# Two-layer trunk with modulated convolution mixers and routed expert passes

A Trainium2 kernel in Tile, and a series of changes to it. Each change is traced through the code, then its result is given.

Each of two layers runs a convolution mixer, a layer norm and a mixture of 32 experts, with the 512 tokens kept in `X` as four row blocks. The experts are handled in 14 passes: one-hot matmuls gather tokens, the weights stream through a six-slot `ring` fed by `pump` and `done`, and `combine` scatters a pass's weighted products back into `X` during the next pass. Tokens past an expert's fixed slots go through `beyond()`, a run-time conditional with counted loops. Working tiles share 21 `w2` slots, 4 `w4` slots, 4 `ws` slots and eight PSUM banks split over tags "a", "b" and "c". The framework derives semaphores from tile accesses, and a tile's slot is free again after its last reader.

## The inputs

The reference program's inputs, by name, type and shape:

~~~text
x: float32 [1, 512, 1024]
c: float32 [1, 1024]
ada_w: float32 [2, 1024, 6144]
ada_b: float32 [2, 6144]
a_w_in: float32 [1, 1024, 2048]
a_b_in: float32 [1, 2048]
a_w_dw: float32 [1, 31, 1024]
a_b_dw: float32 [1, 1024]
a_ln_g: float32 [1, 1024]
a_ln_b: float32 [1, 1024]
a_w_out: float32 [1, 1024, 1024]
a_b_out: float32 [1, 1024]
b_w_in: float32 [1, 1024, 3072]
b_w_dw: float32 [1, 3, 1024]
b_w_out: float32 [1, 1024, 1024]
mix_ln_g: float32 [2, 1024]
mix_ln_b: float32 [2, 1024]
ffn_ln_g: float32 [2, 1024]
ffn_ln_b: float32 [2, 1024]
r_w_group: float32 [2, 1024, 4]
r_b_group: float32 [2, 4]
r_w_expert: float32 [2, 1024, 32]
r_b_expert: float32 [2, 32]
e_w_gate: float32 [2, 32, 1024, 512]
e_w_up: float32 [2, 32, 1024, 512]
e_w_down: float32 [2, 32, 512, 1024]
~~~

## The kernel

This version passes the check below. Parts that the changes do not touch are left out, as marked.

~~~python
from collections import deque
from contextlib import ExitStack
from itertools import zip_longest
import concourse.bass as bass
import concourse.tile as tile
from concourse import mybir
from concourse._compat import with_exitstack
F32 = mybir.dt.float32
F32R = mybir.dt.float32r
BF = mybir.dt.bfloat16
I32 = mybir.dt.int32
AF = mybir.ActivationFunctionType
OP = mybir.AluOpType
AX = mybir.AxisListType
ET = mybir.EngineType
D = 1024
SEQ = 512
KD = 8
NQ = 4
DEPTH = 2
NE = 32
NG = 4
CAP = 64
TAPS = 31
ALPHA = (2.0 * DEPTH) ** 0.25
EPS = 1e-5
RING = 6
NW2 = 21
LAST = 4
BIG = 1e30
FAR = 4096.0
PASSES = ((2, 2), (1, 1, 1, 1), (4,), (2, 2), (3, 1), (2, 2), (3, 1), (2, 1, 1), (2, 2), (3, 1), (2, 2), (3, 1),
          (2, 2), (1, 1, 1, 1))
NP = len(PASSES)
SLOTS = [n for p in PASSES for n in p]
FIRST = [sum(len(p) for p in PASSES[:g]) for g in range(NP)]
RANKS = [-2, -1] + [0] * (NE - 2)
for _r, _p in enumerate(sorted(range(2, NE), key=lambda p: (-SLOTS[p], p))):
    RANKS[_p] = _r
STEPS = (0, 1, 1, 1, 1, 1, 1, 0)
SHIFT = ((1, 1), (1, 3), (1, 5), (0, 0))
TAPS_PE = (0, 0, 0, 0, 0, 0, 0, 10)
TAPS_G = (12, 12, 12, 12, 12, 11, 11, 6)
@with_exitstack
def trunk_kernel(ctx: ExitStack, tc: tile.TileContext, x, c, ada_w, ada_b, a_w_in, a_b_in, a_w_dw, a_b_dw,
                 a_ln_g, a_ln_b, a_w_out, a_b_out, b_w_in, b_w_dw, b_w_out, mix_ln_g, mix_ln_b, ffn_ln_g,
                 ffn_ln_b, r_w_group, r_b_group, r_w_expert, r_b_expert, e_w_gate, e_w_up, e_w_down, out,
                 dbg=None, stop=None):
    nc = tc.nc
    sb = ctx.enter_context(tc.tile_pool(name="sb", bufs=1))
    pp = ctx.enter_context(tc.tile_pool(name="pp", bufs=1, space=bass.MemoryType.PSUM))
    ctx.enter_context(tc.manual_schedule())
    V, S, G, PE = nc.vector, nc.scalar, nc.gpsimd, nc.tensor
    def T(shape, dt, tag, bufs=1):
        return sb.tile(shape, dt, name=tag, tag=tag, bufs=bufs)
    def W(shape, dt=F32):
        return sb.tile(shape, dt, name="w2", tag="w2", bufs=NW2)
    def M(shape, dt=F32):
        return sb.tile(shape, dt, name="w4", tag="w4", bufs=4)
    PB = {"a": 4, "b": 2, "c": 2}
    def P(tag, shape=(128, 512)):
        return pp.tile(list(shape), F32, name="p" + tag, tag=tag, bufs=PB[tag])
    def bc(ap, shape):
        return ap.to_broadcast(shape)
    todo, have = deque(), deque()
    state = {"out": 0}
    ids = {}
    def pump(n=RING):
        while todo and state["out"] < n:
            have.append(todo.popleft()())
            state["out"] += 1
    def unit():
        return have.popleft()
    def done(n=1):
        state["out"] -= n
        pump()
    def R(shape):
        return sb.tile(shape, F32, name="ring", tag="ring", bufs=RING)
    def u_ada(i, r, kp):
        def f():
            t = R([128, 2, 2048])
            nc.sync.dma_start(t, ada_w[i, kp * 256:(kp + 1) * 256, r * 2048:(r + 1) * 2048]
                              .rearrange("(k p) n -> p k n", p=128))
            return t
        return f
    def u_ada1(i, v, kq):
        def f():
            t = R([128, 4, D])
            w = ada_w[i, kq * 512:(kq + 1) * 512, v * D:(v + 1) * D].rearrange("(k p) n -> p k n", p=128)
            for z in (slice(0, 3), slice(3, 4)) if kq else (slice(0, 4),):
                nc.sync.dma_start(t[:, z], w[:, z])
            return t
        return f
    def u_ain(q):
        def f():
            t = R([128, KD, 2, 256])
            for h in (1, 0):
                nc.sync.dma_start(t[:, :, h, :], a_w_in[0, :, h * D + q * 256:h * D + q * 256 + 256]
                                  .rearrange("(k p) n -> p k n", p=128))
            return t
        return f
    def u_bin(nb):
        def f():
            t = R([128, 3, KD, 128])
            for z, part in enumerate((1, 2, 0)):
                nc.sync.dma_start(t[:, z], b_w_in[0, :, part * D + nb * 128:part * D + nb * 128 + 128]
                                  .rearrange("(k p) n -> p k n", p=128))
            return t
        return f
    def u_out(w, h):
        def f():
            t = R([128, 4, D])
            nc.sync.dma_start(t, w[h * 512:(h + 1) * 512, :].rearrange("(k p) n -> p k n", p=128))
            return t
        return f
    def experts(i, g):
        if g == 0:
            return [slice(0, 1), slice(1, 2)]
        if (i, g) not in ids:
            ids[i, g] = [bass.ds(nc.values_load(ids[i][:1, p:p + 1], engines=[ET.SP], min_val=0, max_val=NE - 1), 1)
                         for p in range(FIRST[g], FIRST[g] + len(PASSES[g]))]
        return ids[i, g]
    def parts_of_pass(n):
        return [(s, z, h) for h in range(2) for z in range(2) for s in range(n)] + \
               [(s, 2, u) for u in range(2) for s in range(n)]
    def u_pass(i, g, j):
        def f():
            t = R([128, 2, 2048])
            for y, (s, z, h) in enumerate(parts_of_pass(len(PASSES[g]))[2 * j:2 * j + 2]):
                w = (e_w_gate, e_w_up, e_w_down)[z][i, experts(i, g)[s]]
                nc.sync.dma_start(t[:, y], w.rearrange("o (p h k) n -> h p (o k n)", h=2, k=2 if z == 2 else 4)[h])
            return t
        return f
    def u_last(i, d):
        def f():
            n = len(PASSES[-1])
            t = R([128, n, 2, 512])
            for s, e in enumerate(experts(i, NP - 1)):
                nc.sync.dma_start(t[:, s], e_w_down[i, e].rearrange("o (p h k) n -> h p (o k) n", h=2, k=2)
                                  [1][:, :, d * 512:(d + 1) * 512])
            return t
        return f
    def q_ada(i, r):
        return [u_ada(i, r, kp) for kp in range(4)]
    todo += [u_ada1(0, 1, 0), u_ada1(0, 1, 1), u_ain(0), u_ada1(0, 0, 0), u_ada1(0, 0, 1)]
    rest = deque(q_ada(0, 1) + [u_ada1(0, v, kq) for v in (4, 5) for kq in range(2)])
    for nb, n in enumerate(STEPS):
        todo += [u_ain(nb // 2)] if nb and nb % 2 == 0 else []
        todo += [rest.popleft() for _ in range(n)]
    for i in range(DEPTH):
        if i == 1:
            todo += [u_bin(nb) for nb in range(2)]
            for nb in range(2, KD):
                todo += [u_ada1(1, 1 + nb // 2, nb % 2), u_bin(nb)]
        else:
            todo += [rest.popleft()]
        todo += [u_out((a_w_out, b_w_out)[i][0], h) for h in range(2)]
        todo += list(rest) if i == 0 else []
        todo += [u_ada1(1, v, kq) for v in ((1, 0), (5,))[i] for kq in range(2)]
        for g in range(NP):
            n = len(PASSES[g])
            if g < NP - 1:
                todo += [u_pass(i, g, j) for j in range(3 * n)]
            else:
                todo += [u_pass(i, g, j) for j in range(5 * n // 2)] + [u_last(i, d) for d in range(2)]
    rows = [W([128, 128]) for _ in range(5)]
    RC = {}
    def prow(E, t, r, ap):
        n = ap.shape[0]
        E.dma_start(rows[t][r:r + n, :], ap)
        return r + n
    r = prow(nc.sync, 0, 0, c.rearrange("o (r p) -> (o r) p", p=128))
    prow(nc.sync, 0, r, ada_b.rearrange("l (r p) -> (l r) p", p=128))
    X = T([128, NQ, D], F32, "X")
    nc.sync.dma_start(X, x[0].rearrange("(q p) d -> p q d", p=128))
    pump(1)
    r = 0
    for name, ap in (("b_in", a_b_in), ("b_dw", a_b_dw), ("ln_g", a_ln_g), ("ln_b", a_ln_b), ("b_out", a_b_out),
                     ("mg", mix_ln_g), ("mb", mix_ln_b), ("fg", ffn_ln_g), ("fb", ffn_ln_b)):
        RC[name] = r
        r = prow(nc.sync, 1, r, ap.rearrange("l (r p) -> (l r) p", p=128))
        if name == "b_out":
            pump(2)
    n1 = r
    prow(nc.sync, 2, 0, a_w_dw[0, :16].rearrange("k (r p) -> (k r) p", p=128))
    prow(nc.sync, 3, 0, a_w_dw[0, 16:].rearrange("k (r p) -> (k r) p", p=128))
    prow(nc.sync, 4, 0, b_w_dw[0].rearrange("k (r p) -> (k r) p", p=128))
    pump()
    def half(q, h):
        return X[:, q, h * 512:(h + 1) * 512]
    def load_router(i):
        t = W([128, KD, NG + NE])
        S.dma_start(t[:, :, :NG], r_w_group[i].rearrange("(k p) n -> p k n", p=128))
        S.dma_start(t[:, :, NG:], r_w_expert[i].rearrange("(k p) n -> p k n", p=128))
        return t
    def fold_router(i, rw, aff, off):
        p = P("b")
        for k in range(KD):
            PE.matmul(p[:, :NG + NE], bc(off[:, k:k + 1], [128, 128]), rw[:, k, :], start=k == 0, stop=k == KD - 1)
        def finish():
            V.tensor_add(rb[:, i, :], rb[:, i, :], p[:, :NG + NE])
            V.tensor_mul(rw, rw, bc(aff[:, :, None], [128, KD, NG + NE]))
        return finish
    def by_rows(aff, off):
        p = P("b")
        t = W([8, 256])
        for z, a in enumerate((aff, off)):
            PE.transpose(p[:8, z * 128:(z + 1) * 128], a, ident)
        S.activation(t.rearrange("k (a z j) -> k z a j", z=2, j=8),
                     p[:8, :256].rearrange("k (z a j) -> k z a j", z=2, j=8), AF.Copy)
        r = T([128, 2, 8], F32, "aff8")
        for k in range(KD):
            nc.sync.dma_start(r[16 * k:16 * k + 16].rearrange("p z j -> p (z j)"),
                              t[k:k + 1, :].rearrange("o (a y) -> o a y", y=16))
        return r[:, 0], r[:, 1]
    IOTA = dict(allow_small_or_imprecise_dtypes=True)
    jp = W([128, 128], I32)
    G.iota(jp, pattern=[[1, 128]], base=0, channel_multiplier=-1)
    ident = T([128, 128], F32, "ident")
    V.tensor_scalar(ident, jp, 0.0, None, op0=OP.is_equal)
    before = T([128, 128], BF, "before")
    V.tensor_scalar(before, jp, 0.0, None, op0=OP.is_gt)
    ones_b = T([128, 128], BF, "ones_b")
    V.memset(ones_b, 1.0)
    mw = W([128, 128])
    V.memset(mw, 1.0 / D)
    ones = T([128, 32], F32, "ones")
    V.memset(ones, 1.0)
    few = T([128, 6], F32, "few")
    epst, warm, shb = few[:, 0:1], few[:, 1:2], few[:, 2:6]
    V.memset(epst, EPS)
    U = T([128, KD * SEQ], F32, "RC")
# ... lines 233 to 251 left out
    side = {}
    for kind in set(PASSES):
        if len(kind) > 1:
            t = side[kind] = T([128, len(kind)], F32, "side%d" % (len(side),))
            V.memset(t, 0.0)
            o = 0
            for s, n in enumerate(kind):
                for _ in range(n):
                    V.memset(t[o:o + 32, s:s + 1], 1.0)
# ... lines 261 to 269 left out
    def columns(t, n, dst):
        p = P("b")
        PE.transpose(p[:, :n], rows[t][:n, :], ident[:n, :n])
        S.activation(dst, p[:, :n], AF.Copy)
    def pcol(name, j, n=1):
        return colP[:, RC[name] + j:RC[name] + j + n]
# ... lines 276 to 281 left out
    class Ada:
        def __init__(self, i, v, tag, n=2):
            self.i, self.v, self.n, self.tag, self.k, self.p = i, v, n, tag, 0, None
# ... lines 285 to 297 left out
        def copy(self):
            self.s = W([128, 256 * self.n])
            S.activation(self.s, self.p, AF.Copy)
            return self
        def finish(self):
# ... lines 303 to 315 left out
        def __init__(self, i, v, tag, room):
            super().__init__(i, v, tag, 1)
            self.acc, self.s = room[:2], room[2][:, :256]
# ... lines 319 to 330 left out
        def copy(self):
            self.p = P(self.tag, (128, 256))
            for j in range(4):
                PE.matmul(self.p[32 * j:32 * j + 32, :], ones, self.acc[j // 2][:, j % 2 * 256:j % 2 * 256 + 256],
                          start=True, stop=True)
            S.activation(self.s, self.p, AF.Copy)
            return self
    class AdaP(AdaV):
        def __init__(self, i, v, tag, room):
            super().__init__(i, v, tag, room)
            self.z, self.w, self.at = room[3:], None, 0
        def step(self, n):
            for j in range(self.at, min(16, self.at + n)):
# ... lines 344 to 352 left out
                self.at = j + 1
    def mod(i, v):
        return mods[i][:, v * 8:v * 8 + 8]
    def affine(g, b, sc, sh):
        a = T([128, KD], F32, "affA", 2)
        o = T([128, KD], F32, "affB", 2)
        V.tensor_mul(a, g, sc)
        V.tensor_mul(o, b, sc)
        V.tensor_add(o, o, sh)
        return a, o
    def row(cols, scale=1.0, tag="b"):
        res = []
        for h in range(2):
            p = P(tag)
            for b in range(4):
                PE.transpose(p[:, b * 128:(b + 1) * 128], bc(cols[:, h * 4 + b:h * 4 + b + 1], [128, 128]), ident)
            res.append(W([128, 512]))
            S.activation(res[h], p, AF.Copy, scale=scale)
        return res
    def split(hi, lo, x, E=None):
        S.activation(hi, x, AF.Copy)
        (E or V).tensor_sub(lo, x, hi.bitcast(F32))
    def mm3(p, ah, al, bh, bl, start, stop):
        PE.matmul(p, ah, bh, start=start, stop=False)
        PE.matmul(p, ah, bl, start=False, stop=False)
        PE.matmul(p, al, bh, start=False, stop=stop)
    def spread(halves, then=None, between=None):
        st = T([128, 2, 6], F32, "bst", 2)
        for h in range(2):
# ... lines 382 to 390 left out
    def invert(mv):
        V.reciprocal(mv[:, 2:3], mv[:, 2:3])
        V.tensor_scalar(mv[:, 3:4], mv[:, 0:1], mv[:, 2:3], -1.0, op0=OP.mult, op1=OP.mult)
    def ln(q, then=None):
        mv = spread([half(q, 0), half(q, 1)], then)
        invert(mv)
        for h in range(2):
            if h:
                V.tensor_scalar(half(q, h), half(q, h), mv[:, 2:3], mv[:, 3:4], op0=OP.mult, op1=OP.add)
            else:
                S.activation(half(q, h), half(q, h), AF.Identity, bias=mv[:, 3:4], scale=mv[:, 2:3])
    def to_channels(q, a, o):
        res = []
        for h in range(2):
# ... lines 405 to 409 left out
            for b in range(4):
# ... lines 411 to 413 left out
                else:
                    V.tensor_scalar(t[:, b, :], p[:, b, :], a[:, k:k + 1], o[:, k:k + 1], op0=OP.mult, op1=OP.add)
            res.append(t)
        return res
    def scale_rows(q, a, o):
        for h in range(2):
            G.tensor_mul(half(q, h), half(q, h), a[h])
            G.tensor_add(half(q, h), half(q, h), o[h])
    class Out:
        def __init__(self, grow, inner):
            self.w, self.grow, self.ws, self.u, self.ready = [unit(), unit()], grow, {}, {}, -1
            self.inner = inner
        def fold(self, k):
            self.ws[k] = []
            for h in range(2):
                z = self.w[k // 4][:, k % 4, h * 512:(h + 1) * 512]
                if self.inner:
                    G.tensor_mul(z, z, self.grow[h])
                hi = W([128, 512], F32R)
                S.activation(hi, z, AF.Copy)
                self.ws[k].append((hi, W([128, 512], F32R), z))
        def low(self, k):
            self.ready = k
            for hi, lo, z in self.ws[k]:
                V.tensor_sub(lo, z, hi.bitcast(F32))
            if k % 4 == 3:
                done()
        def early(self, k, u):
            t = W([128, 512], F32R), W([128, 512], F32R)
            split(*t, u)
            self.u[k] = t
        def run(self, uT, pre, uh, ul, extra, turn, copies, logits, choose, fill, hook):
            def u(k):
                if k not in self.u:
                    pre(k)
                    S.activation(uh[:, k, :], uT[k // 2][:, k % 2, :], AF.Copy)
            def u_low(k):
                if k not in self.u:
                    V.tensor_sub(ul[:, k, :], uT[k // 2][:, k % 2, :], uh[:, k, :].bitcast(F32))
                    self.u[k] = uh[:, k, :], ul[:, k, :]
            def prod(k, q, halves=(0, 1)):
                qs = slice(q * 128, (q + 1) * 128)
                ukh, ukl = self.u[k]
                for h in halves:
                    mm3(acc[q, h], ukh[:, qs], ukl[:, qs], *self.ws[k][h][:2], start=k == 0, stop=k == KD - 1)
            last = range(KD - LAST, KD)
            u(0)
# ... lines 461 to 485 left out
            for q in range(NQ):
                if q < 3:
                    for k in last:
                        prod(k, q)
                    if q == 2:
                        turn(0)
                else:
                    for h in range(2):
                        for k in last:
                            prod(k, q, (h,))
                        if h == 0:
                            turn(1)
                for h in range(2):
                    t = acc[q, h]
                    if not self.inner:
                        t = W([128, 512])
                        V.tensor_mul(t, acc[q, h], self.grow[h])
                    V.scalar_tensor_tensor(half(q, h), half(q, h), ALPHA, t, op0=OP.mult, op1=OP.add)
                def then():
                    if q >= 2:
                        copies(q - 2)
                        hook("high", q - 1)
                ln(q, then)
                if q == 0:
                    hook("high", 0)
            turn(2)
            copies(2)
            logits(0)
            logits(1)
            hook("low", 0)
            if extra:
                side_ada.s = W([128, 256])
                side_ada.copy()
                done()
            turn(3)
            copies(3)
            hook("high", 3)
            hook("low", 1)
            logits(2)
            logits(3)
# ... lines 526 to 528 left out
    for k in range(KD):
# ... lines 530 to 532 left out
        if k % 2:
            S.activation(xT[k // 2][:, k % 2, :], p, AF.Copy)
        else:
            V.tensor_copy(xT[k // 2][:, k % 2, :], p)
    Ada(0, 1, "b", 1).step(2).copy().finish()
    hT = T([128, KD, SEQ], F32, "RB")
    for k in range(KD):
        if k % 3 == 2:
            S.activation(hT[:, k, :], xT[k // 2][:, k % 2, :], AF.Copy, scale=mod(0, 1)[:, k:k + 1])
        else:
            V.tensor_scalar(hT[:, k, :], xT[k // 2][:, k % 2, :], mod(0, 1)[:, k:k + 1], None, op0=OP.mult)
    def columns_of_taps():
        for t, n, dst in ((1, n1, colP), (2, 128, dwc[:, :128]), (3, 120, dwc[:, 128:]), (4, 24, dwb)):
            columns(t, n, dst)
    class Shift:
        def spread(self):
            self.c = W([128, KD, 32])
            V.tensor_copy(self.c, bc(mod(0, 0)[:, :, None], [128, KD, 32]))
        def step(self, w):
            p = P("b", (128, 128))
# ... lines 553 to 557 left out
            self.s = W([128, 128])
            S.activation(self.s, p, AF.Copy)
        def finish(self):
            q = P("b", (128, 128))
            PE.transpose(q, self.s, ident)
            V.tensor_add(shb.rearrange("p (h e) -> p h e", h=2),
                         q.rearrange("p (h e r) -> p h e r", h=2, r=32)[:, :, :, 0],
                         pcol("b_in", 0, 16).rearrange("p (h e) -> p h e", h=2)[:, :, :2])
    uT = [M([128, 2, SEQ]) for _ in range(4)]
    vt = [uT[k // 2][:, k % 2, :] for k in range(KD)]
    def conv(nb):
        u = ut[nb]
        def src(j):
            return u[:, j:j + SEQ], dwc[:, j * 8 + nb:j * 8 + nb + 1]
        ne, ng = TAPS_PE[nb], TAPS_G[nb]
        vp = W([128, 512])
        for j in range(ng):
            a, wj = src(j)
            z = W([128, 512]) if j else vp
            S.activation(z, a, AF.Copy, scale=wj)
            if j:
                G.tensor_add(vp, vp, z)
# ... lines 580 to 584 left out
        t = W([128, 512])
        for n, j in enumerate(range(ng + ne, TAPS)):
            a, wj = src(j)
            if n == 1 and nb >= 2:
                V.scalar_tensor_tensor(acc[n], a, wj, m0, op0=OP.mult, op1=OP.subtract)
            elif n < 2:
# ... lines 591 to 598 left out
    def build_diag(nb):
        diag[nb] = [W([128, 4, 128]) for _ in range(0, TAPS_PE[nb], 4)]
        for j in range(TAPS_PE[nb]):
            t = TAPS_G[nb] + j
            S.activation(diag[nb][j // 4][:, j % 4, :], ident, AF.Copy, scale=dwc[:, t * 8 + nb:t * 8 + nb + 1])
    def moments(k):
        sq = W([128, 512])
        S.activation(sq, vt[k], AF.Square)
        for z, src in enumerate((vt[k], sq)):
            for q in range(NQ):
                PE.matmul(pm[32 * q:32 * q + 32, z, :], mw[:, 32 * q:32 * q + 32], src[:, q * 128:(q + 1) * 128],
                          start=k == 0 and z == 0, stop=k == KD - 1 and z == 1)
    def gate(nb):
        pg, pa = pga[nb]
        b = shb if nb < 2 else pcol("b_in", 0, 16)
        sg = W([128, 512])
        S.activation(sg, pg, AF.Sigmoid, bias=b[:, 2 + nb:3 + nb] if nb < 2 else b[:, 8 + nb:9 + nb], scale=1.0)
        V.scalar_tensor_tensor(ut[nb][:, TAPS - 1:], pa, b[:, nb:nb + 1], sg, op0=OP.add, op1=OP.mult)
# ... lines 617 to 714 left out
    def add_bias(q):
        for h in range(2):
            G.tensor_add(half(q, h), half(q, h), gb[h])
# ... lines 718 to 730 left out
    for i in range(DEPTH):
        small = W([128, 512])
        def part(o, *shape):
            n = 1
            for d in shape:
                n *= d
            t = small[:, o:o + n]
            return t if len(shape) == 1 else t.rearrange("p (a b) -> p a b", a=shape[0])
# ... lines 739 to 741 left out
        O = T([128, NQ, NE], BF, "r_O")
# ... lines 743 to 746 left out
        def turn(q):
            hr[q] = [P("b", (128, 4, 128)) for _ in range(2)]
            for k in range(KD):
                PE.transpose(hr[q][k // 4][:, k % 4, :], X[:, q, k * 128:(k + 1) * 128], ident)
        def copies(q):
            for h in range(2):
                t = W([128, 4, 128])
                if h and q == NQ - 1:
                    V.tensor_copy(t, hr[q][h])
                else:
                    S.activation(t, hr[q][h], AF.Copy)
                hr[q][h] = t
        def logits(q):
            p = P("a")
            for k in range(KD):
                PE.matmul(p[:, :3 * (NG + NE)].rearrange("p (r n) -> p r n", r=3), hr[q][k // 4][:, k % 4, :],
                          bc(rw[:, k, None, :], [128, 3, NG + NE]), start=k == 0, stop=k == KD - 1)
            V.tensor_add(Lg[:, q, :], p[:, :NG], rb[:, i, :NG])
            V.tensor_add(Ew[:, q, :], p[:, NG:NG + NE], rb[:, i, NG:])
# ... lines 766 to 788 left out
        def by_group(t):
            return t.rearrange("p q (g e) -> p q g e", g=NG)
        def hook(what, q):
            qs = slice(q * 128, (q + 1) * 128)
            hi, lo, x = nh[:, :, qs], nl[:, :, qs], X[:, q, :].rearrange("p (n k) -> p k n", k=KD)
            if what == "high":
                S.activation(hi, x, AF.Copy)
            else:
                V.tensor_sub(lo, x, hi.bitcast(F32))
# ... lines 798 to 810 left out
        VW = W([128, 2, NQ, NE])
        V.scalar_tensor_tensor(VW[:, 0], pos[:, :, :NE], FAR, O, op0=OP.add, op1=OP.mult)
        V.tensor_scalar(VW[:, 0], VW[:, 0], -FAR, None, op0=OP.add)
        def hits(dst, e):
            V.tensor_tensor(dst, bc(slot[:, None, :dst.shape[2]], dst.shape), bc(e[:, :, None], dst.shape),
                            op=OP.is_equal)
# ... lines 817 to 827 left out
        def pair(Q, at, passes=(0, 1), t=None):
            t = t or [W([128, 2, 256], F32R) for _ in range(2)]
            for h in range(2):
                for j in passes:
                    onehot(t[h][:, :, j * 128:j * 128 + 128], 2 * Q + j, at[:, 2 * h:2 * h + 2])
            return t
        def oh(Q, q, j=None):
            r = ohs[Q][q // 2][:, q % 2, :]
            return r if j is None else r[:, j * 128:j * 128 + 128]
        def xe(Q, k, j=None):
            r = xes[Q][k // 4][:, k % 4, :]
            return r if j is None else r[:, j * 128:j * 128 + 128]
        def gather(Q, k0, n=2):
            if k0 == 0:
                xes.append([M([128, 4, 256]) for _ in range(2)])
            ps = [P("c", (128, 2, 256)) for _ in range(n // 2)]
            for part, src in enumerate((nh, nl)):
                for k in range(k0, k0 + n):
                    for q in range(NQ):
                        PE.matmul(ps[(k - k0) // 2][:, k % 2], src[:, k, q * 128:(q + 1) * 128], oh(Q, q),
                                  start=q == 0 and part == 0 and k % 2 == 0, stop=q == NQ - 1 and part == 1 and k % 2 == 1)
            affe, offe = maps
            for p in ps:
                k = k0
                S.activation(xe(Q, k), p[:, 0], AF.Identity, bias=offe[:, k:k + 1], scale=affe[:, k:k + 1])
                k = k0 + 1
                V.tensor_scalar(xe(Q, k), p[:, 1], affe[:, k:k + 1], offe[:, k:k + 1], op0=OP.mult, op1=OP.add)
                k0 += 2
# ... lines 856 to 868 left out
        hook("low", 2)
        def by_expert(z):
            p = P("a")
            for q in range(NQ):
                PE.transpose(p[:NE, q * 128:(q + 1) * 128], VW[:, z, q, :], ident)
            t = W([NE, 512])
            S.activation(t, p[:NE, :], AF.Copy)
            return t
        def by_place(t, tag):
            p = P("a", (128, NQ, 128))
            for q in range(NQ):
                PE.matmul(p[:, q, :NE], t[:, q * 128:(q + 1) * 128], perm, start=True, stop=True)
            d = T([128, NQ, NE], F32, tag)
            V.tensor_copy(d, p[:, :, :NE])
            return d
        def places(t):
            p = P("a", (128, NQ, 128))
            for q in range(NQ):
                PE.matmul(p[:, q, :NE], t[:, q * 128:(q + 1) * 128], perm, start=True, stop=True)
            n = W([128, NQ, NE])
            G.iota(n, pattern=[[128, NQ], [0, NE]], base=0, channel_multiplier=1, **IOTA)
            d = W([128, NQ, 4 * NE], F32R)
            z = d.rearrange("p q (e z) -> p q e z", z=4)
            V.tensor_copy(z[:, :, :, 0], p[:, :, :NE])
            V.tensor_sub(z[:, :, :, 1], p[:, :, :NE], z[:, :, :, 0].bitcast(F32))
            V.tensor_copy(z[:, :, :, 2], n)
            V.tensor_copy(z[:, :, :, 3], n)
            return d
# ... lines 897 to 933 left out
        def slots_of(ohq, e, kind, C=None):
            n = len(kind)
            p = P("c")
            for q in range(NQ):
                PE.matmul(p[:, :4 * n], ohq(q), Wd[:, q, 4 * e:4 * e + 4 * n], start=q == 0, stop=q == NQ - 1)
            w = T([128, 10], F32, "ws", 4)
            if n == 1:
                V.tensor_reduce(w[:, 8:9], p[:, :2], axis=AX.X, op=OP.add)
            else:
                V.scalar_tensor_tensor(w[:, :2 * n].rearrange("p (n z) -> p n z", z=2),
                                       p[:, :4 * n].rearrange("p (n z) -> p n z", z=4)[:, :, :2], 1.0,
                                       bc(side[kind][:, :, None], [128, n, 2]), op0=OP.mult, op1=OP.mult,
                                       accum_out=w[:, 8:9])
            V.tensor_copy(w[:, 9:10], p[:, 2:3])
            if C is None:
                C = W([128, 512], F32R)
            for q in range(NQ):
                V.tensor_scalar(C[:, q * 128:(q + 1) * 128], slot, 128.0 * q, w[:, 9:10], op0=OP.add, op1=OP.is_equal)
            return w[:, 8:9], C
        def add_out(q, d, p):
            V.tensor_add(half(q, d), half(q, d), p)
        def combine(pend, j):
            if pend is not None:
                C, ys = pend
                q, d = divmod(j, 2)
                p = P("b")
                for z in range(2):
                    PE.matmul(p, C[:, q * 128:(q + 1) * 128], ys[d][z], start=z == 0, stop=z == 1)
                add_out(q, d, p)
        def block(e, rest, eid, tiles):
            (C, yh, yl, oh), (xa, xb), ox, wt = tiles
            t = oh.rearrange("p (q c) -> p q c", q=NQ)
            for s in range(2):
                hits(t[:, :, s * CAP:(s + 1) * CAP], rest)
            w, _ = slots_of(lambda q: t[:, q, :], e, (4,), C)
            for h, xt in enumerate((xa, xb)):
                p = P("c")
                for q in range(NQ):
                    for z, src in enumerate((nh, nl)):
                        PE.matmul(p.rearrange("p (k n) -> p k n", n=128), t[:, q, :],
                                  src[:, 4 * h:4 * h + 4, q * 128:(q + 1) * 128], start=q == 0 and z == 0,
                                  stop=q == NQ - 1 and z == 1)
                S.activation(xt, p, AF.Copy)
                p = P("c", (128, 4, 128))
                for b in range(4):
# ... lines 979 to 984 left out
            for k in range(KD):
                for z, src in enumerate((e_w_gate, e_w_up)):
                    S.dma_start(wt[:, z, :], src[i, eid].rearrange("o (p k) n -> k p (o n)", k=KD)[k])
                for f in range(2):
# ... lines 989 to 997 left out
            for f in range(4):
                o = f % 2 * 128 + f // 2 * 64
                S.dma_start(wt.rearrange("p a b -> p (a b)"),
                            e_w_down[i, eid, f * 128:(f + 1) * 128, :].rearrange("o p n -> p (o n)"))
                for d in range(2):
                    PE.matmul(p[d * 64:d * 64 + 64, :], xb[:, o:o + 64], wt[:, d, :], start=f == 0, stop=f == 3)
            for d in range(2):
                z = slice(d * 64, d * 64 + 64)
                V.scalar_tensor_tensor(xa[z], p[z], w[z], GF[d][z], op0=OP.mult, op1=OP.mult)
            split(yh, yl, xa)
            for q in range(NQ):
# ... lines 1009 to 1014 left out
        def blocks(j):
            return nc.values_load(nbi[:1, j:j + 1], min_val=0, max_val=SEQ // CAP)
        def beyond():
            most = blocks(NE)
            with tc.If(most > 0):
                tiles = ([W([128, 512], F32R) for _ in range(4)], [W([128, 512]) for _ in range(2)],
                         [W([128, 4, 128]) for _ in range(2)], M([128, 2, 512]))
                for e in range(NE):
                    n = blocks(e)
                    with tc.If(n > 0):
                        eid = bass.ds(nc.values_load(ids[i][:1, e:e + 1], engines=[ET.Activation], min_val=0,
                                                     max_val=NE - 1), 1)
                        V.tensor_scalar(rest, Vd[:, :, e], float(CAP - 32 * SLOTS[e]), None, op0=OP.add)
                        with tc.For_i(0, n):
                            V.tensor_scalar(rest, rest, -float(CAP), None, op0=OP.add)
                            block(e, rest, eid, tiles)
        sums = {}
        def residual(q, tag):
            sums[q] = [P(tag), P(tag)]
            for d in range(2):
                PE.matmul(sums[q][d], ident, half(q, d), start=True, stop=False)
        pend = None
        for g, kind in enumerate(PASSES):
            Q, j = g // 2, g % 2
            ns = len(kind)
            wide = kind[0] if len(set(kind)) == 1 else 1
            cols, o = [], 0
            for s, n in enumerate(kind):
                for _ in range(n // wide):
                    cols.append((s, 32 * o, 32 * (o + wide)))
                    o += wide
            ohq = lambda q: oh(Q, q, j)
            tiles, free = [], 0
            def piece(y):
                while len(tiles) <= y // 2:
                    tiles.append(unit())
                return tiles[y // 2][:, y % 2].rearrange("p (k n) -> p k n", k=4)
            def release(y):
                nonlocal free
                while 2 * free + 2 <= y:
                    done()
                    free += 1
            pgu = [P("a"), P("a")]
            for t in range(2 * KD):
                z, k = t // 4 % 2, t // 8 * 4 + t % 4
                if t % 4 == 0:
                    w = [piece(t // 4 * ns + s) for s in range(ns)]
                for s, a, b in cols:
                    PE.matmul(pgu[z][a:b, :], xe(Q, k, j)[:, a:b],
                              w[s][:, t % 4, :], start=k == 0,
                              stop=k == KD - 1)
                if t % 4 == 3:
                    release((t // 4 + 1) * ns)
                if g == 1:
                    if t == 1:
                        arow, brow = row(pcol("mg", i * 8, 8), ALPHA), row(pcol("mb", i * 8, 8), ALPHA)
                        for q in range(NQ):
                            scale_rows(q, arow, brow)
                    if t in (3, 6):
                        gather(1, 0 if t == 3 else 2)
                    for item in {7: (0,), 9: (1, 2), 11: (3, 4), 13: (5, 6)}.get(t, ()):
                        combine(pend, item)
                elif t in (4, 8, 12):
                    combine(pend, t // 2 - 2)
                    combine(pend, t // 2 - 1)
                if g == 0:
                    if t in (1, 4):
                        gather(0, {1: 4, 4: 6}[t])
                    elif t == 6:
                        weigh()
                    elif t == 11:
                        counts()
                        ohs.append(pair(1, Vd))
                if i == 0 and g == NP - 1 and t == 1:
                    nxt_aff = affine(pcol("fg", 0, 8), pcol("fb", 0, 8), mod(1, 1), mod(1, 0))
                if i == DEPTH - 1 and g == NP - 1 and t == 13:
                    arow, brow = row(pcol("fg", i * 8, 8)), row(pcol("fb", i * 8, 8))
                if t == 12 and 0 < g < NP - 1:
                    ws, C = slots_of(ohq, FIRST[g], kind)
            hid = W([128, 512])
            S.activation(hid, pgu[0], AF.Silu)
            if g == NP - 1:
                S.activation(warm, epst, AF.Sqrt)
            V.tensor_mul(hid, hid, pgu[1])
            if g > 1:
                combine(pend, 6)
            combine(pend, 7)
            if g == NP - 1:
                beyond()
                ws, C = slots_of(ohq, FIRST[g], kind)
            def ahead(n):
                if 0 < Q < NP // 2 - 1:
                    gather(Q + 1, 4 * j + 2 * n)
                elif g == 1:
                    gather(1, 4 + 2 * n)
            if g == 0:
                GF = row(mod(i, 5))
                t = by_expert(1)
            ahead(0)
            pt = P("b")
            for b in range(4):
                PE.transpose(pt[:, b * 128:(b + 1) * 128], hid.rearrange("p (n f) -> p f n", f=4)[:, b], ident)
            hT = W([128, 512])
            V.tensor_copy(hT, pt)
            if g == 0:
                Wd = places(t)
            ahead(1)
            pd = [P("a"), P("a")]
            for u in range(2):
                last = g == NP - 1 and u == 1
                if last:
                    w = [unit(), unit()]
                    w = [[w[d][:, s] for d in range(2)] for s in range(ns)]
                else:
                    w = [piece((4 + u) * ns + s) for s in range(ns)]
                    w = [[v.rearrange("p (f d) n -> p f d n", d=2)[:, :, d] for d in range(2)] for v in w]
                for x in range(4):
                    f, d = (x % 2, x // 2) if last else (x // 2, x % 2)
                    for s, a, b in cols:
                        PE.matmul(pd[d][a:b, :], hT[:, (2 * u + f) * 128 + a:(2 * u + f) * 128 + b], w[s][d][:, f, :],
                                  start=u + f == 0, stop=u + f == 2)
                    if g == NP - 1 and x % 2 and 2 * u + x // 2 < 2 + i:
                        residual(2 * u + x // 2, ("ba", "bca")[i][2 * u + x // 2])
                if last:
                    done(2)
                else:
                    release((5 + u) * ns)
            if g == 0:
                ws, C = slots_of(ohq, FIRST[g], kind)
            ys = [W([128, 512]) for _ in range(2)]
            for d in range(2):
                V.scalar_tensor_tensor(ys[d], pd[d], ws, GF[d], op0=OP.mult, op1=OP.mult)
            for d in range(2):
                y = W([128, 512], F32R), W([128, 512], F32R)
                split(*y, ys[d])
                ys[d] = y
            pend = (C, ys)
            if j == 1 and Q + 2 < NP // 2:
                ohs.append(pair(Q + 2, Vd))
        if dbg is not None and stop == f"moe{i}":
            for j in range(8):
                combine(pend, j)
            nc.sync.dma_start(dbg.rearrange("(q p) d -> p q d", p=128), X)
            return
        C, ys = pend
        mvs = {}
        def total(q):
            for d in range(2):
                for z in range(2):
                    PE.matmul(sums[q][d], C[:, q * 128:(q + 1) * 128], ys[d][z], start=False, stop=z == 1)
        if i == DEPTH - 1:
            for n in range(NQ + 1):
# ... lines 1167 to 1175 left out
                for h in range(2):
# ... lines 1177 to 1180 left out
                    else:
                        S.activation(t, sums[q][h], AF.Identity, bias=mv[:, 3:4], scale=mv[:, 2:3])
                        G.tensor_mul(t, t, arow[h])
                        G.tensor_add(t, t, brow[h])
                    nc.sync.dma_start(out[0, q * 128:(q + 1) * 128, h * 512:(h + 1) * 512], t)
            break
        aff, off = nxt_aff
# ... lines 1188 to 1190 left out
        def channels(q):
            ch[q] = to_channels(q, aff, off)
        def parts_of(q):
            qs = slice(q * 128, (q + 1) * 128)
            for h, t in enumerate(ch[q]):
                split(hh[:, 4 * h:4 * h + 4, qs], hl[:, 4 * h:4 * h + 4, qs], t, G)
        def weights(w, parts, E=None):
            res = []
            for z, h in parts:
                s = W([128, 4, 128], F32R), W([128, 4, 128], F32R)
                split(*s, w[:, z, 4 * h:4 * h + 4, :], E)
                res.append(s)
            return res
        def products(z, qs):
            for k in range(KD):
                wh, wl = ws[2 * z + k // 4]
                mm3(pw[z][:, qs], wh[:, k % 4, :], wl[:, k % 4, :], hh[:, k, qs], hl[:, k, qs], start=k == 0,
                    stop=k == KD - 1)
        parts = [(z, h) for z in range(3) for h in range(2)]
        ch, pw, ws = {}, [], []
        w = unit()
        def normalize(q):
            mv = mvs[q]
            invert(mv)
            for h in range(2):
                S.activation(half(q, h), sums[q][h], AF.Identity, bias=mv[:, 3:4], scale=mv[:, 2:3])
        def plain(z, q):
            if z == len(pw):
                pw.append(P("a"))
            for k in range(KD):
                PE.matmul(pw[z][:, q * 128:(q + 1) * 128], w[:, z, k, :], ch[q][k // 4][:, k % 4, :], start=k == 0,
                          stop=k == KD - 1)
        total(0)
        mvs[0] = spread(sums[0])
        total(1)
        mvs[1] = spread(sums[1], None, lambda: normalize(0))
        residual(2, "a")
        total(2)
# ... lines 1229 to 1308 left out
_INS = ['x', 'c', 'ada_w', 'ada_b', 'a_w_in', 'a_b_in', 'a_w_dw', 'a_b_dw', 'a_ln_g', 'a_ln_b', 'a_w_out', 'a_b_out',
        'b_w_in', 'b_w_dw', 'b_w_out', 'mix_ln_g', 'mix_ln_b', 'ffn_ln_g', 'ffn_ln_b', 'r_w_group', 'r_b_group',
        'r_w_expert', 'r_b_expert', 'e_w_gate', 'e_w_up', 'e_w_down']
_OUTS = [((1, 512, 1024), 'float32')]
def kernel(**inputs):
# ... lines 1314 to 1320 left out
    for name in _INS:
        a = _np.ascontiguousarray(inputs[name])
        arrays[f"in_{name}_dram"] = a
        args.append(nc.dram_tensor(f"in_{name}_dram", a.shape, _mybir.dt.from_np(a.dtype), kind="ExternalInput").ap())
    for i, (shape, dtype) in enumerate(_OUTS):
        dt = _mybir.dt.from_np(_np.dtype(dtype))
        args.append(nc.dram_tensor(f"out_{i}_dram", shape, dt, kind="ExternalOutput").ap())
# ... lines 1328 to 1333 left out
~~~

## The check

Each version is built for the chip and then run in the instruction-level simulator with its race detector on. The run must end, and the outputs must be finite and agree with the reference within bounds. A version can fail by a data race (a PSUM bank conflict among them), a semaphore race, a deadlock, NaN or inf, wrong values, a read of memory that it has not written, or a refusal by the build. The simulator fills memory that was never written with NaN and refuses most reads of bytes that still belong to an earlier tile. Tile gives a tile its slot at its first write; tiles of one tag take their slots in the order in which the code first writes them, while other ready work may be reordered; a deadlock over slots is found when the kernel is built.

## Change 1, to the kernel above

~~~diff
--- before.py
+++ after.py
@@ -1044,6 +1044,8 @@
                     cols.append((s, 32 * o, 32 * (o + wide)))
                     o += wide
             ohq = lambda q: oh(Q, q, j)
+            if g == NP - 1:
+                beyond()
             tiles, free = [], 0
             def piece(y):
                 while len(tiles) <= y // 2:
@@ -1089,7 +1091,7 @@
                     nxt_aff = affine(pcol("fg", 0, 8), pcol("fb", 0, 8), mod(1, 1), mod(1, 0))
                 if i == DEPTH - 1 and g == NP - 1 and t == 13:
                     arow, brow = row(pcol("fg", i * 8, 8)), row(pcol("fb", i * 8, 8))
-                if t == 12 and 0 < g < NP - 1:
+                if t == 12 and g:
                     ws, C = slots_of(ohq, FIRST[g], kind)
             hid = W([128, 512])
             S.activation(hid, pgu[0], AF.Silu)
@@ -1099,9 +1101,6 @@
             if g > 1:
                 combine(pend, 6)
             combine(pend, 7)
-            if g == NP - 1:
-                beyond()
-                ws, C = slots_of(ohq, FIRST[g], kind)
             def ahead(n):
                 if 0 < Q < NP // 2 - 1:
                     gather(Q + 1, 4 * j + 2 * n)
~~~

The change moves beyond() from after combine(pend, 7) to the start of the last pass, and makes that pass call slots_of at t == 12. Two things are to be checked: whether beyond()'s w2 and w4 tiles find slots while pend's C and ys and the last xes tiles are live, and whether ws and C from t == 12 stay intact until ys and total(q) read them.

When pass 13 begins in layer 1, `GF` holds 2 `w2` slots, `Wd` 1, `ohs[6]` 2, and `pend` holds `C` and four halves of `ys`: 10. The body of `beyond()` adds 4 + 2 + 2 = 8, which gives 18 of 21 in layer 1, and `arow, brow` are first written later, at t == 13. In `w4`, `xes[6]` holds 2 of 4 and `M([128, 2, 512])` makes 3; `xes[5]` was last read in pass 11. Pass 12's `ws` tile was last read by that pass's own `ys`, so all four `ws` slots are free for the 32 blocks.

`slots_of` at t == 12 uses `oh(6, q, 1)` and `FIRST[13]` = 28. The conditional block comes before it in the code, and `ws` keeps its slot until `ys` reads it. `C` keeps its `w2` slot until the matmuls of `total(q)`. With `GF` 2, `pend` 5, the new `C`, four rows and `hid`, 13 slots are in use.

`residual` reads `half(q, d)` after `beyond()` and all eight `combine` items, so the sums contain every product.

Verdict: it passes the check.

Result: the version passed the check.

## Change 2, on top of change 1

This one passes the check and is taken as given; a later change starts from it.

~~~diff
--- before.py
+++ after.py
@@ -203,15 +203,14 @@
         return finish
     def by_rows(aff, off):
         p = P("b")
-        t = W([8, 256])
+        t = W([8, 2, 128])
         for z, a in enumerate((aff, off)):
             PE.transpose(p[:8, z * 128:(z + 1) * 128], a, ident)
-        S.activation(t.rearrange("k (a z j) -> k z a j", z=2, j=8),
-                     p[:8, :256].rearrange("k (z a j) -> k z a j", z=2, j=8), AF.Copy)
+        S.activation(t.rearrange("k z c -> k (z c)"), p[:8, :256], AF.Copy)
         r = T([128, 2, 8], F32, "aff8")
-        for k in range(KD):
-            nc.sync.dma_start(r[16 * k:16 * k + 16].rearrange("p z j -> p (z j)"),
-                              t[k:k + 1, :].rearrange("o (a y) -> o a y", y=16))
+        for z in range(2):
+            for k in range(KD):
+                S.dma_start(r[16 * k:16 * k + 16, z, :], t[k:k + 1, z, :].rearrange("o (a j) -> o a j", j=8))
         return r[:, 0], r[:, 1]
     IOTA = dict(allow_small_or_imprecise_dtypes=True)
     jp = W([128, 128], I32)
~~~

## Change 3, to the kernel above

~~~diff
--- before.py
+++ after.py
@@ -1116,8 +1116,6 @@
                 PE.transpose(pt[:, b * 128:(b + 1) * 128], hid.rearrange("p (n f) -> p f n", f=4)[:, b], ident)
             hT = W([128, 512])
             V.tensor_copy(hT, pt)
-            if g == 0:
-                Wd = places(t)
             ahead(1)
             pd = [P("a"), P("a")]
             for u in range(2):
@@ -1139,8 +1137,13 @@
                     done(2)
                 else:
                     release((5 + u) * ns)
-            if g == 0:
-                ws, C = slots_of(ohq, FIRST[g], kind)
+                if g == 0:
+                    if u == 0:
+                        GF = row(mod(i, 5))
+                        t = by_expert(1)
+                        Wd = places(t)
+                    else:
+                        ws, C = slots_of(ohq, FIRST[g], kind)
             ys = [W([128, 512]) for _ in range(2)]
             for d in range(2):
                 V.scalar_tensor_tensor(ys[d], pd[d], ws, GF[d], op0=OP.mult, op1=OP.mult)
~~~

The change builds Wd inside the first pass's down-product loop after u == 0, computing GF and by_expert(1) there a second time, and calls slots_of after u == 1. Two things are to be checked: whether by_expert and places get "a" banks while both pd tiles hold open sums, and whether w2 has slots for the repeated tiles while VW, hT and the other live tiles remain.

Tag "a" has four banks. `hid` has read both `pgu` tiles, and the first `by_expert(1)` copied its bank out before `pd` was written. After u == 0 the two `pd` tiles hold open sums, and the repeated `by_expert(1)` and `places(t)` take one bank each: 2 + 1 + 1 = 4. Their transposes and `start=True` matmuls clear written-bits only in their own bank, as the Trainium skill's "PSUM — Partial Sum Buffer" page states for a first matmul. So u == 1 still adds onto both `pd` sums.

At that point in layer 0 `w2` holds `VW` 1, kept for the second `by_expert(1)`, `ohs[0]` and `ohs[1]` 4, `hT` 1, `rk` 1, which `places` reads as `perm`, `cw` 1, the new `GF` 2, the new `t` 1, and `n` and `d` of `places` 2: 13 of 21. The first `GF` and `t` are rebound unread, so their three slots return after their writes; counting them gives 16.

`Wd` is written after u == 0 and first read by `slots_of` after u == 1. `ws` and `GF` are then read by `ys` behind the loop, so every reader follows its writer.

Verdict: it passes the check.

Result: the version passed the check.

## Change 4, on top of change 2

~~~diff
--- before.py
+++ after.py
@@ -1043,8 +1043,6 @@
                     cols.append((s, 32 * o, 32 * (o + wide)))
                     o += wide
             ohq = lambda q: oh(Q, q, j)
-            if g == NP - 1:
-                beyond()
             tiles, free = [], 0
             def piece(y):
                 while len(tiles) <= y // 2:
@@ -1090,7 +1088,7 @@
                     nxt_aff = affine(pcol("fg", 0, 8), pcol("fb", 0, 8), mod(1, 1), mod(1, 0))
                 if i == DEPTH - 1 and g == NP - 1 and t == 13:
                     arow, brow = row(pcol("fg", i * 8, 8)), row(pcol("fb", i * 8, 8))
-                if t == 12 and g:
+                if t == 12 and 0 < g < NP - 1:
                     ws, C = slots_of(ohq, FIRST[g], kind)
             hid = W([128, 512])
             S.activation(hid, pgu[0], AF.Silu)
@@ -1100,6 +1098,9 @@
             if g > 1:
                 combine(pend, 6)
             combine(pend, 7)
+            if g == NP - 1:
+                beyond()
+                ws, C = slots_of(ohq, FIRST[g], kind)
             def ahead(n):
                 if 0 < Q < NP // 2 - 1:
                     gather(Q + 1, 4 * j + 2 * n)
~~~

The change returns beyond() and the last pass's slots_of to their place after combine(pend, 7), while by_rows keeps its Scalar-queue DMAs. Two things are to be checked: whether ws and C are written for the last pass before ys and total(q) read them, and whether beyond()'s w2, w4 and "c" tiles find slots while hid and the other tiles live at that point remain.

In pass 13 the condition `0 < g < NP - 1` skips t == 12, and `ws, C = slots_of(ohq, FIRST[g], kind)` now follows `beyond()`. It uses `oh(6, q, 1)` and `FIRST[13]` = 28, so it describes that pass's four experts. `ys` reads `ws` after the down products, and `pend = (C, ys)` carries `C` to `total(q)`; both readers stand behind the writer. Pass 12's `ws` tile was last read by pass 12's `ys`, so all four `ws` slots are free when the conditional block starts.

At `beyond()` in layer 1, `w2` holds `hid` 1, `GF` 2, `Wd` 1, `ohs[6]` 2 and `arow, brow` 4: 10. `combine(pend, 7)` stands ahead of the call, so `pend`'s five slots are back. The body's 4 + 2 + 2 = 8 tiles make 18 of 21.

In `w4`, `xes[6]` was last read at t == 15, and the body needs one of four slots. Both "c" banks are free, because pass 12's `slots_of` has read its bank and `gather` is skipped in pass 13. `by_rows` returned its `t` slot once its DMAs had read it.

Verdict: it passes the check.

Result: the version passed the check.
